# A change to a kernel

A Trainium2 kernel in Tile for eight cores. Each change is traced through the code before it is run; then its result is given, and at the end why.

## The inputs

From the reference program:

~~~python
D_MODEL = 1024
BATCH = 1
SEQ = 512
DEPTH = 1
N_META = 16
BLOCK_Q = 128
EPS = 1e-6
ROPE_THETA = 10000.0
ATT_HEADS = 8
Q_LORA = 256
KV_LORA = 128
QK_NOPE = 64
QK_ROPE = 32
V_HEAD = 64
D_ATT = ATT_HEADS * V_HEAD
D_CONV = D_MODEL - D_ATT
CONV_WIDTH = 3
D_MIX = D_ATT + D_CONV
IN_COLS = Q_LORA + KV_LORA + QK_ROPE + 3 * D_CONV
PEER_HEADS = 8
N_KEYS = 128
N_EXPERTS = N_KEYS * N_KEYS
D_KEY = 256
PEER_TOPK = 16
PEER_BLOCK = 64
kernel_name = 'hymba_mla_shortconv_peer_layer'
_drawn_inputs = setup_float32
def setup_float32(seed: int = 0) -> dict:
    key = jax.random.key(0)
    ks = jax.random.split(key, 24)
    f32 = jnp.float32
    def nrm(k, shape, scale):
        return jax.random.normal(k, shape, f32) * scale
    def gain(k, shape):
        return 1.0 + 0.02 * jax.random.normal(k, shape, f32)
    return {
        'x': nrm(ks[0], (BATCH, SEQ, D_MODEL), 1.0),
        'meta_tokens': nrm(ks[1], (N_META, D_MODEL), 1.0),
        'norm1_g': gain(ks[2], (DEPTH, D_MODEL)),
        'w_in': nrm(ks[3], (DEPTH, D_MODEL, IN_COLS), D_MODEL ** -0.5),
        'q_norm_g': gain(ks[4], (DEPTH, Q_LORA)),
        'w_uq': nrm(ks[5], (DEPTH, Q_LORA, ATT_HEADS * (QK_NOPE + QK_ROPE)), Q_LORA ** -0.5),
        'kv_norm_g': gain(ks[6], (DEPTH, KV_LORA)),
        'w_ukv': nrm(ks[7], (DEPTH, KV_LORA, ATT_HEADS * (QK_NOPE + V_HEAD)), KV_LORA ** -0.5),
        'conv_w': nrm(ks[8], (DEPTH, CONV_WIDTH, D_CONV), CONV_WIDTH ** -0.5),
        'conv_b': nrm(ks[9], (DEPTH, D_CONV), 0.01),
        'attn_out_g': gain(ks[10], (DEPTH, D_ATT)),
        'conv_out_g': gain(ks[11], (DEPTH, D_CONV)),
        'w_out': nrm(ks[12], (DEPTH, D_MIX, D_MODEL), D_MIX ** -0.5),
        'norm2_g': gain(ks[13], (DEPTH, D_MODEL)),
        'peer_w_query': nrm(ks[14], (DEPTH, D_MODEL, PEER_HEADS * D_KEY), D_MODEL ** -0.5),
        'peer_keys1': nrm(ks[15], (DEPTH, N_KEYS, D_KEY // 2), (D_KEY // 2) ** -0.5),
        'peer_keys2': nrm(ks[16], (DEPTH, N_KEYS, D_KEY // 2), (D_KEY // 2) ** -0.5),
        'peer_u': nrm(ks[17], (DEPTH, N_EXPERTS, D_MODEL), D_MODEL ** -0.5),
        'peer_v': nrm(ks[18], (DEPTH, N_EXPERTS, D_MODEL), PEER_HEADS ** -0.5),
        'final_g': gain(ks[19], (D_MODEL,)),
    }
def setup_float32(seed=0):
    import zlib
    import numpy as np
    out = dict(_drawn_inputs(seed))
    spreads = {}
    factors = {'q_norm_g': 3.458,
     'conv_b': 4.998,
     'attn_out_g': 9.913,
     'conv_out_g': 10.423,
     'norm2_g': 9.596,
     'final_g': 8.05}
    for name, (base, spread) in spreads.items():
        noise = np.random.default_rng([zlib.crc32(name.encode()), seed]).standard_normal(out[name].shape)
        drawn = base * np.exp(spread * noise) if base else spread * noise
        out[name] = __import__('jax').numpy.asarray(drawn.astype(out[name].dtype))
    for name, factor in factors.items():
        out[name] = (out[name] * factor).astype(out[name].dtype)
    return out
def setup_inputs():
    return {k: jnp.asarray(v).astype(jnp.bfloat16) for k, v in setup_float32(0).items()}
~~~

## The kernel

This version passes the check below. Parts that the changes do not touch are left out, as marked.

~~~python
from contextlib import ExitStack
import numpy as np
import ml_dtypes
from concourse import mybir
import concourse.bass as bass
BF = mybir.dt.bfloat16
F32 = mybir.dt.float32
U32 = mybir.dt.uint32
A = mybir.AluOpType
AF = mybir.ActivationFunctionType
AX = mybir.AxisListType
GR = [list(range(8))]
ALL = ("core_a", "core_b", "hbm")
EPS = 1e-6
N_PRE = 12
def input_shard_spec():
    return {
        "x": (None, ALL, None),
        "meta_tokens": (ALL, None),
        "w_uq": (None, None, ALL),
        "w_ukv": (None, None, ALL),
        "peer_w_query": (None, None, ALL),
        "peer_u": (None, ALL, None),
        "peer_v": (None, ALL, None),
    }
# ... lines 26 to 50 left out
def kernel(tc, ins, outs):
    nc = tc.nc
    v_, s_, g_, t_ = nc.vector, nc.scalar, nc.gpsimd, nc.tensor
# ... lines 54 to 60 left out
    def bcasts(*jobs):
        with tc.collective(replica_groups=GR, shared_outs=[j[0] for j in jobs], sems=len(jobs)) as cc:
            incs = [cc.remote_dma_broadcast_einops(o, i, remote_sem=sem, **{kind: pat}) for (o, i, pat, kind), sem in zip(jobs, cc.sems)]
            for (o, _, _, _), sem, inc in zip(jobs, cc.sems, incs):
                cc.wait_inc(sem, inc, acquire=[o])
            return cc.triggers[-1]
    def bcast(*job):
        return bcasts(job)
    def after(inst, dep):
        tc.add_manual_dep(inst.ins, dep.ins.name, mybir.DependencyInfo(mybir.DependencyClass.Sync, mybir.DependencyReason.DATA), reason="order")
        return inst
    with ExitStack() as st:
        sb = st.enter_context(tc.sbuf_pool(name="sb", bufs=1))
        ps = st.enter_context(tc.psum_pool(name="ps", bufs=1))
        early = tc.sbuf_pool(name="ea", bufs=1)
        ea = early.__enter__()
        def pt(tag, shape, dt=F32, bufs=1):
            return ps.tile(shape, dt, name="ps_" + tag, tag=tag, bufs=bufs)
        def pm(shape, dt=F32):
            return pt("m", shape, dt, 3)
        xt = ea.tile([66, 1024], BF, name="xt")
        win = ea.tile([128, 8, 512], BF, name="win")
        wsrc = ins["w_in"][0].rearrange("(k p) c -> p k c", p=128)
        g1r = ea.tile([8, 128], BF, name="g1r")
        ident_t = sb.tile([128, 128], BF, name="ident")
        ident = ident_t[:]
        vecr = ea.tile([23, 128], BF, name="vecr")
        warm = ea.tile([128, 512], BF, name="warm")
        def warm_pe(n):
            w = pt("c0", [128, 512])
            for _ in range(n):
                t_.matmul(w[:], warm[:, 0:128], warm[:], start=True, stop=True)
# ... lines 93 to 107 left out
        tk = ea.tile([128, 66], F32, name="tk")
# ... lines 109 to 111 left out
        wuq0 = ea.tile([128, 2, 96], BF, name="wuq0")
        nc.sync.dma_start(out=wuq0[:], in_=ins["w_uq"][0].rearrange("(k p) c -> p k c", p=128))
        wukv0 = ea.tile([128, 128], BF, name="wukv0")
        nc.sync.dma_start(out=wukv0[:], in_=ins["w_ukv"][0])
        tq = ea.tile([128, 512], F32, name="tq")
        nc.sync.dma_start(out=tq[0:64, :], in_=tq_d[:])
        mk = ea.tile([128, 2, 128], BF, name="mk")
        nc.sync.dma_start(out=mk[:], in_=mk_d[:])
        wcv = ea.tile([128, 8, 192], BF, name="wcv")
        for slot, part in ((0, 1), (1, 0), (2, 2)):
            nc.sync.dma_start(out=wcv[:, :, slot * 64:slot * 64 + 64], in_=wsrc[:, :, bass.ds(pid * 64 + (416 + part * 512), 64)])
        cb = sb.tile([128, 6, 128], BF, name="cb")
# ... lines 124 to 126 left out
        wo = ea.tile([128, 8, 1024], BF, name="wo")
        wq = sb.tile([128, 8, 256], BF, name="wq")
        uT = [sb.tile([128, 8, 128], BF, name="uT%d" % i) for i in range(16)]
        vv = sb.tile([128, 16, 1024], BF, name="vv")
        keys0 = sb.tile([128, 2, 128], BF, name="keys0")
        keysT = sb.tile([128, 2, 128], BF, name="keysT")
        fg = sb.tile([16, 1024], BF, name="fg")
        un = [None] * 16
        gate = [None]
        def load(out, in_):
            i_ = nc.sync.dma_start(out=out, in_=in_)
            if gate[0] is not None:
                after(i_, gate[0])
        def load_u(i):
            un[i] = sb.tile([128, 1024], BF, name="un", bufs=10)
            load(un[i][:], ins["peer_u"][0, i * 128:(i + 1) * 128, :])
# ... lines 143 to 145 left out
        sel = selw[:, 96:112]
        iotaA = cb[:, 1:3, :].rearrange("p a (b k) -> p (a b) k", k=16)
        epst = sb.tile([128, 1], F32, name="epst")
        v_.memset(epst[:], EPS)
        onesf = ea.tile([66, 128], F32, name="onesf")
        v_.memset(onesf[:], 1.0)
        o256 = sb.tile([128, 128], BF, name="o256")
        v_.memset(o256[:], 1.0 / 256)
        o128 = sb.tile([128, 128], BF, name="o128")
        v_.memset(o128[:], 1.0 / 128)
        ones = sb.tile([128, 128], BF, name="ones")
        v_.memset(ones[:], 1.0)
        o1024 = sb.tile([128, 128], BF, name="o1024")
        v_.memset(o1024[:], 1.0 / 1024)
        lat = ea.tile([128, 4, 66], BF, name="lat")
        v_.memset(lat[:], 0.0)
        Vt = ea.tile([128, 4, 128], BF, name="Vt")
        Vm = ea.tile([16, 128], BF, name="Vm")
# ... lines 164 to 166 left out
        identf = ea.tile([66, 66], F32, name="identf")
        v_.tensor_copy(out=identf[:], in_=ident[0:66, 0:66])
        h2hi = sb.tile([128, 8, 4, 32], BF, name="h2hi")
        h2lo = sb.tile([128, 8, 4, 32], BF, name="h2lo")
        wkh = ea.tile([128, 128], BF, name="wkh")
        g_.memset(wkh[:], 0.0)
        ek = ea.tile([64, 128], BF, name="ek")
        g_.memset(ek[:], 0.0)
        g_.tensor_copy(out=ek[:, 0:64], in_=ident[0:64, 0:64])
        def rsqrt_(out, in_):
            p = in_.shape[0]
            s_.activation(out, in_, AF.Ln, bias=epst[0:p, :])
            s_.activation(out, out, AF.Exp, scale=-0.5)
        junk = ea.tile([66, 1024], BF, name="junk")
        msq = ea.tile([66, 1], F32, name="msq")
        s_.activation(junk[:], xt[:], AF.Square, scale=1.0 / 32, accum_out=msq[:])
        r1 = ea.tile([66, 1], F32, name="r1")
        rsqrt_(r1[:], msq[:])
        xps = pm([128, 8, 66], BF)
        for k in range(8):
            t_.transpose(xps[:, k, :], xt[:, k * 128:(k + 1) * 128], ident[0:66, 0:66])
        g1p = pt("S01", [128, 8], BF)
        t_.transpose(g1p[:], g1r[:], ident[0:8, 0:8])
        g1 = ea.tile([128, 8], F32, name="g1")
        v_.tensor_copy(out=g1[:], in_=g1p[:])
        warm_pe(2)
        xTg = ea.tile([128, 8, 66], BF, name="xTg")
        v_.tensor_tensor(out=xTg[:], in0=xps[:], in1=g1[:].unsqueeze(2).broadcast_to([128, 8, 66]), op=A.mult)
        def win_fix(h):
            ks = slice(4 * h, 4 * h + 4)
            v_.tensor_copy(out=win[:, ks, 416:448], in_=win[:, ks, 384:416])
            v_.tensor_scalar(out=win[:, ks, 448:464], in0=win[:, ks, 400:416], scalar1=-1.0, scalar2=None, op0=A.mult)
            v_.tensor_copy(out=win[:, ks, 464:480], in_=win[:, ks, 384:400])
            v_.tensor_scalar(out=win[:, ks, 480:496], in0=win[:, ks, 400:416], scalar1=-1.0, scalar2=None, op0=A.mult)
            v_.tensor_copy(out=win[:, ks, 496:512], in_=win[:, ks, 384:400])
        dg = ea.tile([66, 66], F32, name="dg")
        v_.tensor_scalar(out=dg[:], in0=identf[:], scalar1=r1[:], scalar2=None, op0=A.mult)
        win_fix(0)
        rps = pt("S2", [128, 66])
        t_.matmul(rps[:], onesf[:], dg[:], start=True, stop=True)
        rbc = ea.tile([128, 66], F32, name="rbc")
        s_.activation(rbc[:], rps[:], AF.Copy)
        xTr = ea.tile([128, 8, 66], BF, name="xTr")
        s_.activation(xTr[:], xps[:], AF.Copy)
        xn = ea.tile([128, 8, 66], BF, name="xn")
        xng = ea.tile([128, 8, 66], F32, name="xng")
        g_.tensor_tensor(out=xng[:], in0=xTr[:], in1=rbc[:].unsqueeze(1).broadcast_to([128, 8, 66]), op=A.mult)
        g_.tensor_tensor(out=xn[:], in0=xng[:], in1=g1[:].unsqueeze(2).broadcast_to([128, 8, 66]), op=A.mult)
        wqh = ea.tile([128, 2, 128], BF, name="wqh")
        g_.tensor_copy(out=wqh[:, :, 0:32], in_=wuq0[:, :, 64:96])
        g_.tensor_scalar(out=wqh[:, :, 32:48], in0=wuq0[:, :, 80:96], scalar1=-1.0, scalar2=None, op0=A.mult)
        g_.tensor_copy(out=wqh[:, :, 48:64], in_=wuq0[:, :, 64:80])
        g_.tensor_copy(out=wqh[:, :, 64:128], in_=wuq0[:, :, 0:64])
        g_.tensor_copy(out=wkh[:, 64:128], in_=wukv0[:, 0:64])
        win_fix(1)
        lps = pm([128, 4, 66])
        for k in range(8):
            for m in range(4):
                t_.matmul(lps[:, m, :], win[:, k, m * 128:(m + 1) * 128], xTg[:, k, :], start=(k == 0 and m == 0), stop=(k == 7 and m == 3))
        cc_ = ea.tile([128, 4, 66], F32, name="cc_")
        v_.tensor_tensor(out=cc_[:], in0=lps[:], in1=rbc[:].unsqueeze(1).broadcast_to([128, 4, 66]), op=A.mult)
        sq = ea.tile([128, 3, 66], BF, name="sq")
        s_.activation(sq[:], cc_[:, 0:3, :], AF.Square)
        sps = pt("S01", [128, 2, 66])
        t_.matmul(sps[:, 0, :], o256[:], sq[:, 0, :], start=True, stop=False)
        t_.matmul(sps[:, 0, :], o256[:], sq[:, 1, :], start=False, stop=True)
        t_.matmul(sps[:, 1, :], o128[:], sq[:, 2, :], start=True, stop=True)
        rs = ea.tile([128, 2, 66], F32, name="rs")
        rsqrt_(rs[:], sps[:])
        vps = pt("S2", [128, 23], BF)
        t_.transpose(vps[:], vecr[:], ident[0:23, 0:23])
        vec = sb.tile([128, 23], F32, name="vec")
        v_.tensor_copy(out=vec[:], in_=vps[:])
        kt1 = ea.tile([64, 66], F32, name="kt1")
        kt2 = ea.tile([64, 66], F32, name="kt2")
        v_.tensor_tensor(out=kt1[:], in0=cc_[0:64, 3, :], in1=tk[0:64, :], op=A.mult)
        v_.tensor_tensor(out=kt2[:], in0=cc_[64:128, 3, :], in1=tk[64:128, :], op=A.mult)
        v_.tensor_tensor(out=lat[0:64, 3, :], in0=kt1[:], in1=kt2[:], op=A.add)
        for c in range(3):
            v_.scalar_tensor_tensor(out=lat[:, c, :], in0=cc_[:, c, :], scalar=vec[:, c:c + 1], in1=rs[:, c // 2, :], op0=A.mult, op1=A.mult)
        warm_pe(8)
        latA = ea.tile([128, 8, 4, 66], BF, name="latA")
        xA = ea.tile([128, 8, 8, 66], BF, name="xA")
        gate[0] = bcasts((latA[:], lat[:], "R p c t -> S p R c t", "repeat"), (xA[:], xn[:], "R p c t -> S p R c t", "repeat"))
        load(cb[:], cb_d[:])
        for q4 in range(4):
            for hf in range(2):
                load(wo[64 * hf:64 * hf + 64, 2 * q4:2 * q4 + 2, :],
                     ins["w_out"][0, 512 * hf:512 * hf + 512, :].rearrange("(r p) c -> p r c", p=64)[:, 2 * q4:2 * q4 + 2, :])
        load(keys0[:, 0, :], ins["peer_keys1"][0])
        load(keys0[:, 1, :], ins["peer_keys2"][0])
# ... lines 258 to 260 left out
        iotaX = sb.tile([128, 128, 16], BF, name="iotaX")
        g_.memset(h2hi[:], 0.0)
        g_.memset(h2lo[:], 0.0)
        g_.tensor_copy(out=iotaX[:], in_=iota.unsqueeze(2).broadcast_to([128, 128, 16]))
        cA = pt("c0", [128, 512])
        cB = pt("c1", [128, 512])
        def conv_k(k):
            t_.matmul(cA[:], wcv[:, k, 0:128], xA[:, :, k, 0:64], start=(k == 0), stop=(k == 7))
            t_.matmul(cB[0:64, :], wcv[:, k, 128:192], xA[:, :, k, 0:64], start=(k == 0), stop=(k == 7))
        scale = float(96 ** -0.5)
        qps = pm([128, 512])
        for k in range(2):
            t_.matmul(qps[:], wqh[:, k, :], latA[:, :, k, 0:64], start=(k == 0), stop=(k == 1))
        qT = ea.tile([128, 512], BF, name="qT")
        v_.tensor_tensor(out=qT[:], in0=qps[:], in1=tq[:], op=A.mult)
        kT = ea.tile([128, 528], BF, name="kT")
        kp1 = pm([128, 512])
        kp2 = pt("S3", [128, 16])
        t_.matmul(kp1[:], wkh[:], latA[:, :, 2, 0:64], start=True, stop=False)
        t_.matmul(kp1[:], ek[:], latA[0:64, :, 3, 0:64], start=False, stop=True)
# ... lines 281 to 284 left out
        ckm = ea.tile([128, 16], BF, name="ckm")
        v_.tensor_copy(out=ckm[:].rearrange("p (r t) -> p r t", r=8), in_=latA[:, :, 2, 64:66])
        vps1 = pm([128, 4, 64])
        for r in range(8):
            t_.matmul(vps1[64 * (r % 2):64 * (r % 2) + 64, r // 2, :], latA[:, r, 2, 0:64], wukv0[:, 64:128], start=True, stop=True)
        s01 = pt("S01", [128, 512])
        s2 = pt("S2", [128, 512])
        s3 = pt("S3", [128, 512])
        sreg = [s01[:, 0:128], s01[:, 128:384], s2[:, 0:384], s3[:]]
        qs = [qT[:, qt * 128:(qt + 1) * 128] for qt in range(4)]
        for qt in range(4):
            t_.matmul(s01[:, 384 + 16 * qt:400 + 16 * qt], qs[qt], kT[:, 512:528], start=True, stop=True)
        for qt in range(4):
# ... lines 298 to 302 left out
            t_.matmul(dst, ident, maskq, start=False, stop=True)
        vps2 = pm([16, 64])
        t_.matmul(vps2[:], ckm[:], wukv0[:, 64:128], start=True, stop=True)
        s_.activation(Vt[:, :, 0:64], vps1[:], AF.Copy)
        s_.activation(Vm[:, 0:64], vps2[:], AF.Copy)
        dm = ea.tile([128, 4, 128], BF, name="dm")
        mx = ea.tile([128, 4], F32, name="mx")
        mxm = ea.tile([128, 4], F32, name="mxm")
        nmx = ea.tile([128, 4], F32, name="nmx")
        pay = ea.tile([128, 8, 64], BF, name="pay")
        lz = ea.tile([64, 512], F32, name="lz")
        def rowmax(qt):
            v_.reduce_max(out=mx[:, qt:qt + 1], in_=sreg[qt], axis=AX.X)
        def negmax(qt):
            c_ = slice(qt, qt + 1)
            v_.tensor_scalar(out=nmx[:, c_], in0=mx[:, c_], scalar1=mxm[:, c_], scalar2=-1.0, op0=A.max, op1=A.mult)
        def diag(qt):
            v_.tensor_scalar(out=dm[:, qt, :], in0=ident, scalar1=nmx[:, qt:qt + 1], scalar2=None, op0=A.mult)
        v_.reduce_max(out=mxm[:], in_=s01[:, 384:448].rearrange("p (a b) -> p a b", a=4), axis=AX.X)
        rowmax(0)
        rowmax(1)
# ... lines 324 to 334 left out
        def probs(qt):
            n = (qt + 1) * 128
            sT = pm([128, 512])
            om = sT[0:16, n:n + 128] if qt < 3 else s01[0:16, 0:128]
            for kt in range(qt + 1):
                o = sT[:, kt * 128:(kt + 1) * 128]
# ... lines 341 to 346 left out
            pT = ea.tile([128, n], BF, name="pT%d" % qt)
            pTm = ea.tile([16, 128], BF, name="pTm%d" % qt)
# ... lines 349 to 351 left out
        def values(qt):
            po, pT, pTm = pr[qt]
            t_.matmul(po, Vm[:], pTm[:], start=True, stop=False)
            for kt in range(qt + 1):
                t_.matmul(po, Vt[:, kt, :], pT[:, kt * 128:(kt + 1) * 128], start=False, stop=(kt == qt))
        def zinv(qt):
            z_ = lz[:, qt * 128:(qt + 1) * 128]
            s_.activation(z_, pr[qt][0][64:128, :], AF.Ln)
            s_.activation(z_, z_, AF.Exp, scale=-1.0)
        def attn_out(qt):
            v_.tensor_tensor(out=pay[0:64, 2 * qt:2 * qt + 2, :], in0=pr[qt][0][0:64, :].rearrange("p (s t) -> p s t", s=2),
                             in1=lz[:, qt * 128:(qt + 1) * 128].rearrange("p (s t) -> p s t", s=2), op=A.mult)
# ... lines 364 to 382 left out
        us = ea.tile([128, 514], F32, name="us")
# ... lines 384 to 388 left out
        zf = ea.tile([128, 514], F32, name="zf")
        z = zf[64:128, :]
        v_.tensor_tensor(out=z[:, 0:2], in0=cB[64:128, 0:2], in1=us[64:128, 0:2], op=A.mult)
        v_.tensor_tensor(out=z[:, 2:514], in0=cA[0:64, :], in1=us[0:64, 2:514], op=A.mult)
        cvf = ea.tile([128, 512], F32, name="cvf")
# ... lines 394 to 396 left out
        zinv(2)
        v_.tensor_scalar(out=cva, in0=z[:, 2:514], scalar1=cw(2), scalar2=cw(3), op0=A.mult, op1=A.add)
        attn_out(2)
        v_.scalar_tensor_tensor(out=cva, in0=z[:, 1:513], scalar=cw(1), in1=cva, op0=A.mult, op1=A.add)
        values(3)
        zinv(3)
        v_.scalar_tensor_tensor(out=cva, in0=z[:, 0:512], scalar=cw(0), in1=cva, op0=A.mult, op1=A.add)
        attn_out(3)
        v_.tensor_tensor(out=pay[64:128, :, :].rearrange("p s t -> p (s t)"), in0=cA[64:128, :], in1=cva, op=A.mult)
        rcv = ea.tile([128, 8, 64], BF, name="rcv")
        bcast(rcv[:], pay[:], "R p S f -> S p R f", "rearrange")
        ups = {}
        def trans_pe(i, tag="m"):
            ups[i] = pt(tag, [128, 8, 128], BF, 3 if tag == "m" else 1)
            for k in range(8):
                t_.transpose(ups[i][:, k, :], un[i][:, k * 128:(k + 1) * 128], ident)
        def trans_cp(i, eng):
            if eng is v_:
                v_.tensor_copy(out=uT[i][:], in_=ups[i][:])
            else:
                s_.activation(uT[i][:], ups[i][:], AF.Copy)
        def trans(i, eng, tag="m"):
            trans_pe(i, tag)
            trans_cp(i, eng)
        for i in range(5):
            trans(i, (v_, s_)[i % 2])
        sqm = ea.tile([128, 8, 64], BF, name="sqm")
        s_.activation(sqm[:], rcv[:], AF.Square)
        atg = ea.tile([128, 8, 64], F32, name="atg")
        v_.tensor_tensor(out=atg[:], in0=rcv[:], in1=vec[:, 7:15].unsqueeze(2).broadcast_to([128, 8, 64]), op=A.mult)
        mps = pm([128, 64])
        for k in range(8):
            t_.matmul(mps[:], blk, sqm[:, k, :], start=(k == 0), stop=(k == 7))
        warm_pe(3)
        rsm = ea.tile([128, 64], F32, name="rsm")
        rsqrt_(rsm[:], mps[:])
        mix = ea.tile([128, 8, 64], BF, name="mix")
        v_.tensor_tensor(out=mix[:], in0=atg[:], in1=rsm[:].unsqueeze(1).broadcast_to([128, 8, 64]), op=A.mult)
        wps = pm([128, 8, 64])
        for m in range(8):
            for k in range(8):
                t_.matmul(wps[:, m, :], wo[:, k, m * 128:(m + 1) * 128], mix[:, k, :], start=(k == 0), stop=(k == 7))
        trans_pe(5, "S3")
        trans_pe(6, "c1")
        h2 = ea.tile([128, 8, 64], F32, name="h2")
        v_.tensor_tensor(out=h2[:], in0=wps[:], in1=xTr[:, :, 0:64], op=A.add)
        sq2 = ea.tile([128, 8, 64], BF, name="sq2")
        s_.activation(sq2[:], h2[:], AF.Square)
        hg = ea.tile([128, 8, 64], F32, name="hg")
        v_.tensor_tensor(out=hg[:], in0=h2[:], in1=vec[:, 15:23].unsqueeze(2).broadcast_to([128, 8, 64]), op=A.mult)
        nps = pt("S2", [128, 64])
        for k in range(8):
            t_.matmul(nps[:], o1024[:], sq2[:, k, :], start=(k == 0), stop=(k == 7))
        rs2 = ea.tile([128, 64], F32, name="rs2")
        rsqrt_(rs2[:], nps[:])
        X2, x2 = [], []
        for hf in range(2):
            x2.append(ea.tile([128, 4, 64], BF, name="x2_%d" % hf))
            v_.tensor_tensor(out=x2[hf][:], in0=hg[:, 4 * hf:4 * hf + 4, :], in1=rs2[:].unsqueeze(1).broadcast_to([128, 4, 64]), op=A.mult)
            X2.append(sb.tile([128, 8, 4, 64], BF, name="X2_%d" % hf))
        gate[0] = bcasts(*((X2[hf][:], x2[hf][:], "R p k t -> S p R k t", "repeat") for hf in range(2)))
        X2k = lambda k: X2[k // 4][:, :, k % 4, :]
        h2c = h2[:].rearrange("p m (c t) -> p m c t", c=4)
        v_.tensor_copy(out=h2hi[:, :, :, 0:16], in_=h2c)
        v_.tensor_tensor(out=h2lo[:, :, :, 0:16], in0=h2c, in1=h2hi[:, :, :, 0:16], op=A.subtract)
        kps = pt("S01", [128, 2, 128], BF)
        for h in range(2):
            t_.transpose(kps[:, h, :], keys0[:, h, :], ident)
        v_.tensor_copy(out=keysT[:], in_=kps[:])
# ... lines 466 to 469 left out
        hT = sb.tile([128, 1024], F32, name="hT")
        for h in range(2):
            hps = pt(("c0", "S2")[h], [128, 512])
            for q in range(4):
                for j, part in enumerate((h2hi, h2lo)):
                    t_.matmul(hps[:, q * 128:(q + 1) * 128], part[:, 4 * h + q].rearrange("p c t -> p (c t)"), ident, start=(q == 0 and j == 0), stop=(q == 3 and j == 1))
            if h:
                v_.tensor_copy(out=hT[:, 512:1024], in_=hps[:])
            else:
                s_.activation(hT[:, 0:512], hps[:], AF.Copy)
        crit.__exit__(None, None, None)
        for i in range(N_PRE, 16):
            load_u(i)
        for i in range(16):
            load(vv[:, i, :], ins["peer_v"][0, i * 128:(i + 1) * 128, :])
        load(fg[:], ins["final_g"][:].unsqueeze(0).broadcast_to([16, 1024]))
        early.__exit__(None, None, None)
        wk = st.enter_context(tc.sbuf_pool(name="wk", bufs=2, reuse_waits="tile"))
        actg = [wk.tile([128, 4, 512], BF, name="act%d" % g, bufs=1) for g in range(4)]
        qT2 = wk.tile([128, 2, 4, 128], BF, name="qT2", bufs=1)
        hks, obs, oas, Gr, yrs = {}, {}, {}, {}, {}
        def queries():
            qp = [pm([128, 512]) for _ in range(2)]
            a0 = pm([128, 512])
            for ks in (range(0, 4), range(4, 8)):
                for h in range(2):
                    for k in ks:
                        t_.matmul(qp[h][:], wq[:, k, h * 128:(h + 1) * 128], X2k(k), start=(k == 0), stop=(k == 7))
                m1(0, a0, ks)
            for h in range(2):
                qo = qT2[:, h].rearrange("p c (r t) -> p r c t", r=8)
                qi = qp[h][:].rearrange("p (r c t) -> p r c t", r=8, c=4)
                if h:
                    v_.tensor_copy(out=qo, in_=qi)
                else:
                    s_.activation(qo, qi, AF.Copy)
        def scores(c):
            sp = pm([128, 256])
            for h in range(2):
                t_.matmul(sp[:, h * 128:(h + 1) * 128], qT2[:, h, c, :], keysT[:, h, :], start=True, stop=True)
            sc = wk.tile([128, 2, 128], F32, name="sc%d" % c, bufs=1)
            s_.activation(sc[:].rearrange("p a b -> p (a b)"), sp[:], AF.Copy)
            return sc
        def topk(c, sc):
            v16 = wk.tile([128, 2, 16], F32, name="v16")
            i16 = wk.tile([128, 2, 16], U32, name="i16")
            rep = wk.tile([128, 2, 128], F32, name="rep", bufs=1)
            for h in range(2):
                v_.max(out=v16[:, h, 0:8], in_=sc[:, h, :])
                v_.max_index(out=i16[:, h, 0:8], in_max=v16[:, h, 0:8], in_values=sc[:, h, :])
                v_.match_replace(out=rep[:, h, :], in_to_replace=v16[:, h, 0:8], in_values=sc[:, h, :], imm_value=-3e38)
                v_.max(out=v16[:, h, 8:16], in_=rep[:, h, :])
                v_.max_index(out=i16[:, h, 8:16], in_max=v16[:, h, 8:16], in_values=rep[:, h, :])
            cand = wk.tile([128, 16, 16], F32, name="cand", bufs=1)
            v_.tensor_tensor(out=cand[:], in0=v16[:, 0, :].unsqueeze(2).broadcast_to([128, 16, 16]),
                             in1=v16[:, 1, :].unsqueeze(1).broadcast_to([128, 16, 16]), op=A.add)
            candf = cand[:].rearrange("p a b -> p (a b)")
            best = wk.tile([128, 16], F32, name="best")
            fl = wk.tile([128, 16], U32, name="fl")
            rep2 = wk.tile([128, 256], F32, name="rep2", bufs=1)
            v_.max(out=best[:, 0:8], in_=candf)
            v_.max_index(out=fl[:, 0:8], in_max=best[:, 0:8], in_values=candf)
            v_.match_replace(out=rep2[:], in_to_replace=best[:, 0:8], in_values=candf, imm_value=-3e38)
            v_.max(out=best[:, 8:16], in_=rep2[:])
            v_.max_index(out=fl[:, 8:16], in_max=best[:, 8:16], in_values=rep2[:])
            nb = wk.tile([128, 1], F32, name="nb")
            zz = wk.tile([128, 1], F32, name="zz")
            th = wk.tile([128, 16], F32, name="th")
            th1 = wk.tile([128, 16], F32, name="th1")
            ex = wk.tile([128, 16], F32, name="ex")
            v_.tensor_scalar(out=nb[:], in0=best[:, 0:1], scalar1=-0.5, scalar2=None, op0=A.mult)
            s_.activation(th[:], best[:], AF.Tanh, scale=0.5, bias=nb[:])
            ab = wk.tile([128, 2, 16], U32, name="ab")
            v_.tensor_scalar(out=ab[:, 0, :], in0=fl[:], scalar1=4, scalar2=None, op0=A.logical_shift_right)
            v_.tensor_scalar(out=ab[:, 1, :], in0=fl[:], scalar1=15, scalar2=None, op0=A.bitwise_and)
            abf = wk.tile([128, 2, 16], BF, name="abf")
            v_.tensor_copy(out=abf[:], in_=ab[:])
            i16f = wk.tile([128, 2, 16], BF, name="i16f")
            v_.tensor_copy(out=i16f[:], in_=i16[:])
            oh = wk.tile([128, 2, 16, 16], BF, name="oh", bufs=1)
            for h in range(2):
                v_.tensor_tensor(out=oh[:, h], in0=abf[:, h, :].unsqueeze(1).broadcast_to([128, 16, 16]), in1=iotaA, op=A.is_equal)
            v_.tensor_tensor(out=oh[:], in0=oh[:], in1=i16f[:].unsqueeze(3).broadcast_to([128, 2, 16, 16]), op=A.mult)
            exg = wk.tile([128, 3, 16], BF, name="exg")
            ef = wk.tile([128, 2, 16], F32, name="ef")
            v_.reduce_sum(out=ef[:], in_=oh[:].rearrange("p h a k -> p h k a"), axis=AX.X)
            v_.tensor_copy(out=exg[:, 0:2, :], in_=ef[:])
            v_.tensor_scalar(out=th1[:], in0=th[:], scalar1=-1.0, scalar2=1.0, op0=A.mult, op1=A.add)
            v_.reciprocal(out=th1[:], in_=th1[:])
            v_.scalar_tensor_tensor(out=ex[:], in0=th[:], scalar=1.0, in1=th1[:], op0=A.add, op1=A.mult)
            v_.reduce_sum(out=zz[:], in_=ex[:], axis=AX.X)
            v_.reciprocal(out=zz[:], in_=zz[:])
            v_.tensor_scalar(out=exg[:, 2, :], in0=ex[:], scalar1=zz[:], scalar2=None, op0=A.mult)
            return exg
        def send(exg):
            er = wk.tile([16, 3, 8, 16], BF, name="er")
            bcast(er[:], exg[:], "R (S p) a k -> S p a R k", "rearrange")
            return er
        def onehots(c, er):
            hp = pt("S01", [128, 3, 16], BF)
            for a in range(3):
                t_.transpose(hp[:, a, :], er[:, a].rearrange("p h k -> p (h k)"), ident[0:16, 0:16])
            hk = wk.tile([128, 3, 16], BF, name="hk")
            v_.tensor_copy(out=hk[:], in_=hp[:])
            ob = wk.tile([128, 128, 16], BF, name="ob", bufs=1)
            oa = wk.tile([128, 128, 16], BF, name="oa", bufs=1)
            bc = lambda a: hk[:, a, :].unsqueeze(1).broadcast_to([128, 128, 16])
            v_.tensor_tensor(out=ob[:], in0=iotaX[:], in1=bc(1), op=A.is_equal)
            v_.tensor_tensor(out=oa[:], in0=iotaX[:], in1=bc(0), op=A.is_equal)
            v_.tensor_tensor(out=oa[:], in0=oa[:], in1=bc(2), op=A.mult)
            return ob, oa
        def gates(c, ob, oa):
            Gs = wk.tile([128, 8, 16, 16], BF, name="Gs")
            for q4 in range(4):
                gp = pt(("S2", "S3", "c0", "c1")[q4], [128, 4, 128])
                for q in range(4):
                    tt = q4 * 4 + q
                    t_.matmul(gp[:, q, :], ob[:, :, tt], oa[:, :, tt], start=True, stop=True)
                s_.activation(Gs[:, :, :, q4 * 4:q4 * 4 + 4].rearrange("p s i t -> p t s i"), gp[:].rearrange("p t (s i) -> p t s i", s=8), AF.Copy)
            gr = wk.tile([128, 8, 16, 16], BF, name="gr%d" % c, bufs=1)
            bcast(gr[:].rearrange("p r i t -> p r (i t)"), Gs[:].rearrange("p r i t -> p r (i t)"), "R p S f -> S p R f", "rearrange")
            return gr
        def m1(i, ap_=None, ks=range(8)):
            if ap_ is None:
                ap_ = pm([128, 512])
            for k in ks:
                t_.matmul(ap_[:], uT[i][:, k, :], X2k(k), start=(k == 0), stop=(k == 7))
            if 7 in ks:
                return s_.activation(actg[i // 4][:, i % 4, :], ap_[:], AF.Gelu_apprx_tanh)
        def gated(c):
            GA = []
            for g in range(4):
                ga = wk.tile([128, 4, 8, 16], BF, name="GA%d" % g)
                v_.tensor_tensor(out=ga[:], in0=Gr[c][:, :, 4 * g:4 * g + 4, :].rearrange("p r i t -> p i r t"),
                                 in1=actg[g][:].rearrange("p i (r t) -> p i r t", r=8)[:, :, :, c * 16:(c + 1) * 16], op=A.mult)
                GA.append(ga)
            return GA
        def m2_mm(GA, op_, hs, ii=range(16)):
            for i in ii:
                for h in hs:
                    t_.matmul(op_[h], GA[i // 4][:, i % 4].rearrange("p r t -> p (r t)"), vv[:, i, h * 512:(h + 1) * 512], start=(i == 0), stop=(i == 15))
        def m2_out(c):
            return [pm([128, 512])[:] for h in range(2)] if c % 2 == 0 else [pt("c%d" % h, [128, 512])[:] for h in range(2)]
        def m2(c, GA, mid=None):
            op_ = m2_out(c)
            m2_mm(GA, op_, (0, 1), range(8))
            if mid:
                mid()
            m2_mm(GA, op_, (0, 1), range(8, 16))
            y = wk.tile([128, 1024], BF, name="y")
            s_.activation(y[:, 0:512], op_[0], AF.Copy)
            v_.tensor_copy(out=y[:, 512:1024], in_=op_[1])
            yr = wk.tile([128, 1024], BF, name="yr")
            bcast(yr[:], y[:], "R (S p) f -> S (R p) f", "rearrange")
            return [yr[:, 0:512], yr[:, 512:1024]]
        def m2_half(c, GA, op_, h):
            m2_mm(GA, op_, (h,))
            y = wk.tile([128, 512], BF, name="yh%d" % h, bufs=1)
            s_.activation(y[:, 0:256], op_[h][:, 0:256], AF.Copy)
            v_.tensor_copy(out=y[:, 256:512], in_=op_[h][:, 256:512])
            yr = wk.tile([128, 512], BF, name="yrh%d" % h, bufs=1)
            bcast(yr[:], y[:], "R (S p) f -> S (R p) f", "rearrange")
            return yr[:]
        def resid(c, h):
            fp = pt(("S01", "S2")[h], [16, 512])
            for q in range(4):
                m = h * 4 + q
                o = fp[:, q * 128:(q + 1) * 128]
                t_.matmul(o, h2hi[:, m, c, 0:16], ident, start=(q == 0), stop=False)
                t_.matmul(o, h2lo[:, m, c, 0:16], ident, start=False, stop=False)
            return fp
        def reduce_(c, h, fp, yr, ss):
            t_.matmul(fp[:], sel[:, 0:16], yr, start=False, stop=True)
            fj = wk.tile([16, 512], BF, name="fj", bufs=1)
            s_.activation(fj[:], fp[:], AF.Square, scale=1.0 / 32, accum_out=ss[:, h:h + 1])
        def prescale(fp, f0):
            v_.tensor_tensor(out=f0[:, 0:512], in0=fp[:, 0:512], in1=fg[:, 0:512], op=A.mult)
            return f0[:, 0:512]
        def finish(c, f0, fp, ss):
            rf = wk.tile([16, 1], F32, name="rf")
            v_.tensor_tensor(out=rf[:], in0=ss[:, 0:1], in1=ss[:, 1:2], op=A.add)
            rsqrt_(rf[:], rf[:])
            of = wk.tile([16, 1024], BF, name="of", bufs=1)
            s_.activation(of[:, 0:512], f0, AF.Copy, scale=rf[:])
            v_.scalar_tensor_tensor(out=of[:, 512:1024], in0=fp, scalar=rf[:], in1=fg[:, 512:1024], op0=A.mult, op1=A.mult)
            oall = wk.tile([128, 1024], BF, name="oall")
            bcast(oall[:], of[:], "R p f -> S (R p) f", "repeat")
            dst = outs[0][0].rearrange("(r c t) d -> c r t d", r=8, c=4)[c]
            nc.sync.dma_start(out=dst, in_=oall[:])
        def final(c, yr):
            ss = wk.tile([16, 2], F32, name="ss")
            f = wk.tile([16, 1024], F32, name="f", bufs=1)
            rows = slice(32 * c, 32 * c + 16)
            for h in range(2):
                fp = pt(("S01", "S2")[h], [128, 512])
                t_.matmul(fp[:], selw[:, 96 - 32 * c:224 - 32 * c], yr[h], start=True, stop=True)
                cols = slice(h * 512, (h + 1) * 512)
                v_.tensor_tensor(out=f[:, cols], in0=fp[rows, :], in1=hT[rows, cols], op=A.add)
                fj = wk.tile([16, 512], BF, name="fj", bufs=1)
                s_.activation(fj[:], f[:, cols], AF.Square, scale=1.0 / 32, accum_out=ss[:, h:h + 1])
            finish(c, prescale(f, f), f[:, 512:1024], ss)
        with tc.manual_schedule(engines={mybir.EngineType.PE, mybir.EngineType.DVE}):
            queries()
            scs = [scores(c) for c in range(4)]
            er, oh, yr = {}, {}, {}
            er[0] = send(topk(0, scs[0]))
            er[1] = send(topk(1, scs[1]))
            trans(N_PRE, s_, "c1")
            for i in range(1, 16):
                if N_PRE <= i < 15:
                    trans(i + 1, s_, "c1")
                last_gelu = m1(i)
                if i == 5:
                    oh[0] = onehots(0, er[0])
                    ex2 = topk(2, scs[2])
                if i == 8:
                    Gr[0] = gates(0, *oh[0])
                    er[2] = send(ex2)
                    oh[1] = onehots(1, er[1])
                    ex3 = topk(3, scs[3])
                if i == 12:
                    Gr[1] = gates(1, *oh[1])
                    er[3] = send(ex3)
                    oh[2] = onehots(2, er[2])
            after(s_.preload_act_table_set("natural_log_exp_and_others"), last_gelu)
            GA = gated(0)
            Gr[2] = gates(2, *oh[2])
            oh[3] = onehots(3, er[3])
            def mid():
                Gr[3] = gates(3, *oh[3])
            yr[0] = m2(0, GA, mid)
            yr[1] = m2(1, gated(1))
            final(0, yr[0])
            yr[2] = m2(2, gated(2))
            final(1, yr[1])
            GA, op_ = gated(3), m2_out(3)
            y0 = m2_half(3, GA, op_, 0)
            final(2, yr[2])
            y1 = m2_half(3, GA, op_, 1)
            ss = wk.tile([16, 2], F32, name="ss")
            fp0 = resid(3, 0)
            reduce_(3, 0, fp0, y0, ss)
            f0 = prescale(fp0, wk.tile([16, 1024], F32, name="f", bufs=1))
# ... lines 713 to 716 left out
~~~

## The check

Each version is built for the chip and then run in the instruction-level simulator with its race detector on. The run must end, and the outputs must be finite and agree with the reference within bounds. A version can fail by a data race, a semaphore race, a deadlock, NaN or inf, wrong values, a read of memory that it has not written, or a refusal by the build. The simulator fills memory that was never written with NaN and refuses most reads of bytes that still belong to an earlier tile. Tile gives a tile its slot at its first write; tiles of one tag take their slots in the order in which the code first writes them, while other ready work may be reordered; a deadlock over slots is found when the kernel is built.

## Change 1, to the kernel above

~~~diff
--- before.py
+++ after.py
@@ -510,72 +510,83 @@
             sc = wk.tile([128, 2, 128], F32, name="sc%d" % c, bufs=1)
             s_.activation(sc[:].rearrange("p a b -> p (a b)"), sp[:], AF.Copy)
             return sc
-        def topk(c, sc):
-            v16 = wk.tile([128, 2, 16], F32, name="v16")
-            i16 = wk.tile([128, 2, 16], U32, name="i16")
-            rep = wk.tile([128, 2, 128], F32, name="rep", bufs=1)
-            for h in range(2):
-                v_.max(out=v16[:, h, 0:8], in_=sc[:, h, :])
-                v_.max_index(out=i16[:, h, 0:8], in_max=v16[:, h, 0:8], in_values=sc[:, h, :])
-                v_.match_replace(out=rep[:, h, :], in_to_replace=v16[:, h, 0:8], in_values=sc[:, h, :], imm_value=-3e38)
-                v_.max(out=v16[:, h, 8:16], in_=rep[:, h, :])
-                v_.max_index(out=i16[:, h, 8:16], in_max=v16[:, h, 8:16], in_values=rep[:, h, :])
-            cand = wk.tile([128, 16, 16], F32, name="cand", bufs=1)
-            v_.tensor_tensor(out=cand[:], in0=v16[:, 0, :].unsqueeze(2).broadcast_to([128, 16, 16]),
-                             in1=v16[:, 1, :].unsqueeze(1).broadcast_to([128, 16, 16]), op=A.add)
+        def together(*chains):
+            chains = list(chains)
+            while chains:
+                for ch in list(chains):
+                    if next(ch, None) is None:
+                        chains.remove(ch)
+        v16, i16 = {}, {}
+        def top_a(c, h):
+            sc = scs[c][:, h, :]
+            if h == 0:
+                v16[c] = wk.tile([128, 2, 16], F32, name="v16")
+                i16[c] = wk.tile([128, 2, 16], U32, name="i16")
+            v, i = v16[c], i16[c]
+            yield v_.max(out=v[:, h, 0:8], in_=sc)
+            yield v_.max_index(out=i[:, h, 0:8], in_max=v[:, h, 0:8], in_values=sc)
+            yield v_.match_replace(out=sc, in_to_replace=v[:, h, 0:8], in_values=sc, imm_value=-3e38)
+            yield v_.max(out=v[:, h, 8:16], in_=sc)
+            yield v_.max_index(out=i[:, h, 8:16], in_max=v[:, h, 8:16], in_values=sc)
+        def top_b(c, exg):
+            v16_, i16_ = v16[c], i16[c]
+            cand = wk.tile([128, 16, 16], F32, name="cand")
+            yield v_.tensor_tensor(out=cand[:], in0=v16_[:, 0, :].unsqueeze(2).broadcast_to([128, 16, 16]),
+                                   in1=v16_[:, 1, :].unsqueeze(1).broadcast_to([128, 16, 16]), op=A.add)
             candf = cand[:].rearrange("p a b -> p (a b)")
             best = wk.tile([128, 16], F32, name="best")
             fl = wk.tile([128, 16], U32, name="fl")
-            rep2 = wk.tile([128, 256], F32, name="rep2", bufs=1)
-            v_.max(out=best[:, 0:8], in_=candf)
-            v_.max_index(out=fl[:, 0:8], in_max=best[:, 0:8], in_values=candf)
-            v_.match_replace(out=rep2[:], in_to_replace=best[:, 0:8], in_values=candf, imm_value=-3e38)
-            v_.max(out=best[:, 8:16], in_=rep2[:])
-            v_.max_index(out=fl[:, 8:16], in_max=best[:, 8:16], in_values=rep2[:])
+            i16f = wk.tile([128, 2, 16], BF, name="i16f")
+            yield v_.max(out=best[:, 0:8], in_=candf)
+            yield v_.tensor_copy(out=i16f[:], in_=i16_[:])
+            yield v_.max_index(out=fl[:, 0:8], in_max=best[:, 0:8], in_values=candf)
+            yield v_.match_replace(out=candf, in_to_replace=best[:, 0:8], in_values=candf, imm_value=-3e38)
+            yield v_.max(out=best[:, 8:16], in_=candf)
+            yield v_.max_index(out=fl[:, 8:16], in_max=best[:, 8:16], in_values=candf)
             nb = wk.tile([128, 1], F32, name="nb")
             zz = wk.tile([128, 1], F32, name="zz")
             th = wk.tile([128, 16], F32, name="th")
             th1 = wk.tile([128, 16], F32, name="th1")
             ex = wk.tile([128, 16], F32, name="ex")
-            v_.tensor_scalar(out=nb[:], in0=best[:, 0:1], scalar1=-0.5, scalar2=None, op0=A.mult)
+            yield v_.tensor_scalar(out=nb[:], in0=best[:, 0:1], scalar1=-0.5, scalar2=None, op0=A.mult)
             s_.activation(th[:], best[:], AF.Tanh, scale=0.5, bias=nb[:])
             ab = wk.tile([128, 2, 16], U32, name="ab")
-            v_.tensor_scalar(out=ab[:, 0, :], in0=fl[:], scalar1=4, scalar2=None, op0=A.logical_shift_right)
-            v_.tensor_scalar(out=ab[:, 1, :], in0=fl[:], scalar1=15, scalar2=None, op0=A.bitwise_and)
+            yield v_.tensor_scalar(out=ab[:, 0, :], in0=fl[:], scalar1=4, scalar2=None, op0=A.logical_shift_right)
+            yield v_.tensor_scalar(out=ab[:, 1, :], in0=fl[:], scalar1=15, scalar2=None, op0=A.bitwise_and)
             abf = wk.tile([128, 2, 16], BF, name="abf")
-            v_.tensor_copy(out=abf[:], in_=ab[:])
-            i16f = wk.tile([128, 2, 16], BF, name="i16f")
-            v_.tensor_copy(out=i16f[:], in_=i16[:])
-            oh = wk.tile([128, 2, 16, 16], BF, name="oh", bufs=1)
+            yield v_.tensor_copy(out=abf[:], in_=ab[:])
+            oh = wk.tile([128, 2, 16, 16], BF, name="oh")
             for h in range(2):
-                v_.tensor_tensor(out=oh[:, h], in0=abf[:, h, :].unsqueeze(1).broadcast_to([128, 16, 16]), in1=iotaA, op=A.is_equal)
-            v_.tensor_tensor(out=oh[:], in0=oh[:], in1=i16f[:].unsqueeze(3).broadcast_to([128, 2, 16, 16]), op=A.mult)
-            exg = wk.tile([128, 3, 16], BF, name="exg")
+                yield v_.tensor_tensor(out=oh[:, h], in0=abf[:, h, :].unsqueeze(1).broadcast_to([128, 16, 16]), in1=iotaA, op=A.is_equal)
+            yield v_.tensor_scalar(out=th1[:], in0=th[:], scalar1=-1.0, scalar2=1.0, op0=A.mult, op1=A.add)
+            yield v_.tensor_tensor(out=oh[:], in0=oh[:], in1=i16f[:].unsqueeze(3).broadcast_to([128, 2, 16, 16]), op=A.mult)
+            yield v_.reciprocal(out=th1[:], in_=th1[:])
             ef = wk.tile([128, 2, 16], F32, name="ef")
-            v_.reduce_sum(out=ef[:], in_=oh[:].rearrange("p h a k -> p h k a"), axis=AX.X)
-            v_.tensor_copy(out=exg[:, 0:2, :], in_=ef[:])
-            v_.tensor_scalar(out=th1[:], in0=th[:], scalar1=-1.0, scalar2=1.0, op0=A.mult, op1=A.add)
-            v_.reciprocal(out=th1[:], in_=th1[:])
-            v_.scalar_tensor_tensor(out=ex[:], in0=th[:], scalar=1.0, in1=th1[:], op0=A.add, op1=A.mult)
-            v_.reduce_sum(out=zz[:], in_=ex[:], axis=AX.X)
-            v_.reciprocal(out=zz[:], in_=zz[:])
-            v_.tensor_scalar(out=exg[:, 2, :], in0=ex[:], scalar1=zz[:], scalar2=None, op0=A.mult)
-            return exg
-        def send(exg):
-            er = wk.tile([16, 3, 8, 16], BF, name="er")
+            yield v_.reduce_sum(out=ef[:], in_=oh[:].rearrange("p h a k -> p h k a"), axis=AX.X)
+            yield v_.scalar_tensor_tensor(out=ex[:], in0=th[:], scalar=1.0, in1=th1[:], op0=A.add, op1=A.mult)
+            yield v_.tensor_copy(out=exg[:, 0:2, :], in_=ef[:])
+            yield v_.reduce_sum(out=zz[:], in_=ex[:], axis=AX.X)
+            yield v_.reciprocal(out=zz[:], in_=zz[:])
+            yield v_.tensor_scalar(out=exg[:, 2, :], in0=ex[:], scalar1=zz[:], scalar2=None, op0=A.mult)
+        def choose(c):
+            exg = wk.tile([128, 6, 16], BF, name="exg")
+            together(top_b(c, exg[:, 0:3]), top_b(c + 1, exg[:, 3:6]))
+            er = wk.tile([16, 6, 8, 16], BF, name="er")
             bcast(er[:], exg[:], "R (S p) a k -> S p a R k", "rearrange")
-            return er
-        def onehots(c, er):
+            return [er[:, 0:3], er[:, 3:6]]
+        def columns(er):
             hp = pt("S01", [128, 3, 16], BF)
             for a in range(3):
                 t_.transpose(hp[:, a, :], er[:, a].rearrange("p h k -> p (h k)"), ident[0:16, 0:16])
             hk = wk.tile([128, 3, 16], BF, name="hk")
             v_.tensor_copy(out=hk[:], in_=hp[:])
+            return hk
+        def onehots(hk):
             ob = wk.tile([128, 128, 16], BF, name="ob", bufs=1)
             oa = wk.tile([128, 128, 16], BF, name="oa", bufs=1)
             bc = lambda a: hk[:, a, :].unsqueeze(1).broadcast_to([128, 128, 16])
+            v_.tensor_tensor(out=oa[:], in0=iotaX[:], in1=bc(0), op=A.is_equal)
             v_.tensor_tensor(out=ob[:], in0=iotaX[:], in1=bc(1), op=A.is_equal)
-            v_.tensor_tensor(out=oa[:], in0=iotaX[:], in1=bc(0), op=A.is_equal)
             v_.tensor_tensor(out=oa[:], in0=oa[:], in1=bc(2), op=A.mult)
             return ob, oa
         def gates(c, ob, oa):
@@ -652,7 +663,7 @@
             of = wk.tile([16, 1024], BF, name="of", bufs=1)
             s_.activation(of[:, 0:512], f0, AF.Copy, scale=rf[:])
             v_.scalar_tensor_tensor(out=of[:, 512:1024], in0=fp, scalar=rf[:], in1=fg[:, 512:1024], op0=A.mult, op1=A.mult)
-            oall = wk.tile([128, 1024], BF, name="oall")
+            oall = wk.tile([128, 1024], BF, name="oall", bufs=1)
             bcast(oall[:], of[:], "R p f -> S (R p) f", "repeat")
             dst = outs[0][0].rearrange("(r c t) d -> c r t d", r=8, c=4)[c]
             nc.sync.dma_start(out=dst, in_=oall[:])
@@ -671,34 +682,36 @@
         with tc.manual_schedule(engines={mybir.EngineType.PE, mybir.EngineType.DVE}):
             queries()
             scs = [scores(c) for c in range(4)]
-            er, oh, yr = {}, {}, {}
-            er[0] = send(topk(0, scs[0]))
-            er[1] = send(topk(1, scs[1]))
+            hk, oh, yr = {}, {}, {}
+            together(*(top_a(c, h) for c in (0, 1) for h in range(2)))
+            er01 = choose(0)
+            together(*(top_a(c, h) for c in (2, 3) for h in range(2)))
             trans(N_PRE, s_, "c1")
             for i in range(1, 16):
                 if N_PRE <= i < 15:
                     trans(i + 1, s_, "c1")
                 last_gelu = m1(i)
-                if i == 5:
-                    oh[0] = onehots(0, er[0])
-                    ex2 = topk(2, scs[2])
-                if i == 8:
+                if i == 7:
+                    hk[0], hk[1] = columns(er01[0]), columns(er01[1])
+                    oh[0] = onehots(hk[0])
+                if i == 9:
                     Gr[0] = gates(0, *oh[0])
-                    er[2] = send(ex2)
-                    oh[1] = onehots(1, er[1])
-                    ex3 = topk(3, scs[3])
-                if i == 12:
+                    oh[1] = onehots(hk[1])
+                    er23 = choose(2)
+                if i == 11:
                     Gr[1] = gates(1, *oh[1])
-                    er[3] = send(ex3)
-                    oh[2] = onehots(2, er[2])
+                if i == 14:
+                    hk[2], hk[3] = columns(er23[0]), columns(er23[1])
+                    oh[2] = onehots(hk[2])
             after(s_.preload_act_table_set("natural_log_exp_and_others"), last_gelu)
             GA = gated(0)
-            Gr[2] = gates(2, *oh[2])
-            oh[3] = onehots(3, er[3])
+            def mid():
+                Gr[2] = gates(2, *oh[2])
+                oh[3] = onehots(hk[3])
+            yr[0] = m2(0, GA, mid)
             def mid():
                 Gr[3] = gates(3, *oh[3])
-            yr[0] = m2(0, GA, mid)
-            yr[1] = m2(1, gated(1))
+            yr[1] = m2(1, gated(1), mid)
             final(0, yr[0])
             yr[2] = m2(2, gated(2))
             final(1, yr[1])
~~~

### Trace

1. Hunks in the order of the diff.
   - Hunk 1a: `topk` becomes generators `top_a`, `top_b` run round-robin by `together`. `rep` and `rep2` go, and `match_replace` writes `sc` and `candf` in place. `cand` and `oh` go from one slot to two.
   - Hunk 1b: `send` becomes `choose(c)`: `exg` is [128,6,16], `er` is [16,6,8,16], one broadcast for two chunks. `columns` (PSUM tag S01, tag `hk`) is split from `onehots`, where `oa` is now first written before `ob`.
   - Hunk 2: `oall` has one slot.
   - Hunk 3: the main order moves. `columns`, `onehots`, `gates` and `choose` sit at i = 7, 9, 11, 14. `gates(2)` with `onehots(hk[3])` runs inside `m2(0)`, and `gates(3)` inside `m2(1)`. PSUM tags S2, S3, c0 and c1 are touched there.

2. `together` removes a chain when `next(ch, None) is None`. Could a chain be cut early by a builder that returns None? The kernel already uses a returned instruction in `last_gelu = m1(i)` and `after(...)`, where it reads `.ins`. That shows it for an activation. For vector calls no printed line uses the return value, so this stays a small doubt.
   First round for c = 0, 1: the list is (0,0), (0,1), (1,0), (1,1). Chain (0,0) creates `v16[0]` and `i16[0]` before (0,1) reads `v16[0]`, and (1,0) does so before (1,1). All names are bound in time.

3. In-place replacement: within one chain the order is max, max_index on the old `sc`, `match_replace(out=sc, ..., in_values=sc)`, then max and max_index on the replaced row. The old code read the second eight from `rep`, which held the same values. Each (c, h) owns `sc[:, h, :]`, and nothing reads `scs[c]` later. Input and output coincide exactly and are not shifted, so the partial overlap that the Trainium skill warns of on the VectorE page is absent. Tile orders the read-after-write pairs. The `candf` case is the same.

4. Slots of two-slot tags. `v16[2]` is first written after `choose(0)`, whose `top_b` chains read `v16[0]` and `v16[1]` last; that is earlier on DVE. `best`, `fl`, `th`, `cand`, `oh` and `i16f` have one slot per chain of a pair, and the second pair starts only in `choose(2)`. In `top_b`, `th` is written by ScalarE from `best` and `nb`, both written before it, and the DVE reader `th1` comes later in program order. `hk[2]`, written at i = 14, takes the slot of `hk[0]`, last read at i = 7; `hk[3]` takes that of `hk[1]`, last read at i = 9. No slot is held by a later reader.

5. Shapes of `choose`: `exg[:, 0:3]` and `exg[:, 3:6]` get rows 0:2 and 2 from their chains, so all six rows are written before the broadcast. With a = 6 the pattern "R (S p) a k -> S p a R k" maps 128 = 8 × 16 partitions to `er` [16,6,8,16]. `columns` takes three transposes from `er[:, a]` flattened to [16,128]. The counts fit.

6. Space in bytes per partition: `rep` −1024, `rep2` −1024, `cand` +1024, `oh` +1024, `exg` +192, `er` +1536, `oall` −2048. The net is −320, so the passing layout does not grow.

7. Loop by hand. i = 1 to 6: only `m1`. i = 7: `columns` twice through the single S01 slot. The second transposes wait for the DVE copy of the first, which is earlier on DVE than anything blocked; then `onehots(hk[0])`. i = 9: `gates(0)` reads `oh[0]`, then `onehots(hk[1])` reuses `oa` and `ob` after those matmuls. i = 11: `gates(1)`, with c1 free from `trans(N_PRE, s_, "c1")`. i = 12 to 14: `trans` on c1 again, after the ScalarE copies of `gates(1)`. i = 14: `onehots(hk[2])` after `gates(1)`. Each wait points backwards.

8. `m2(0, GA, mid)`: `m2_out(0)` has c % 2 == 0, so it takes two slots of tag m (three). `mid` runs `gates(2)` over S2, S3, c0, c1, none of which `m2(0)` holds, then `onehots(hk[3])`. `Gr[2]` is set here, before `gated(2)`. The first `mid` is passed as an object before the name is rebound. This call completes.

9. `m2(1, gated(1), mid)`: can `gates(3)` get its banks? `m2_out(1)` has c % 2 == 1 and returns `[pt("c%d" % h, [128, 512])[:] for h in range(2)]`. So `op_[0]` is tag c0 and `op_[1]` is tag c1, each with `bufs=1` by `pt`'s default. `m2_mm(GA, op_, (0, 1), range(8))` writes both, i = 0 with start, and stops at i = 7 with the accumulation open. Then `mid()` calls `gates(3)`.
   - q4 = 0 takes S2 and q4 = 1 takes S3; both can run.
   - q4 = 2 calls `pt("c0", [128, 4, 128])`. Its first matmul needs the only c0 slot, held by `op_[0]`.
   - The accessors of `op_[0]` still to come are the matmuls of `range(8, 16)` and `s_.activation(y[:, 0:256 * 2], op_[0], AF.Copy)`.

10. Correction to the quotation in step 9: the line reads `s_.activation(y[:, 0:512], op_[0], AF.Copy)`. The argument is unchanged: the slot is released only after this read, and this read needs i = 15's stop matmul.

11. Could PE run `range(8, 16)` first and free c0? The block is under `tc.manual_schedule(engines={mybir.EngineType.PE, mybir.EngineType.DVE})`, so PE keeps the written order, and the code writes all of `gates(3)` before `m2_mm(GA, op_, (0, 1), range(8, 16))`. So the c0 matmul waits for a release that follows instructions behind it on the same queue. Tag c1 at q4 = 3 has the same cycle. In the version before, `mid` was given only to `m2(0)`, whose outputs are in tag m, so the cycle did not exist.

12. Remaining: `gated(3)` needs `Gr[3]`, which is set inside the blocked call, so it follows. `oall` with one slot has its reader DMA and next writer ordered by Tile. The lines after `prescale` are left out and are not relied on.

13. Weighing: steps 2 to 8 leave only the doubt on return values, which is slight. The slot cycle in steps 9 to 11 follows from the PE order and the single c0 slot on every schedule. The build is expected to stop on a slot deadlock over c0 during `gates(3)` inside `m2(1)`.

Verdict before the run: it deadlocks (chance of passing: 3 in 100).

### Result

The version deadlocked.

~~~text
concourse.bass_interp.DeadlockException: Deadlock detected!
Tile ps_c0_1531 (needed by I-1532, InstMatmult from kernel.py::598) is waiting for a slot of tag 'c0' of pool 'ps' (bufs=1); all of that tag's slots are held by ps_c0_1500.
If the tiles on a line above must be live at the same time, raise bufs= for their tag or give some of them another tag.
Core 0, ins I-1533, InstMatmult from kernel.py::598 deadlocked waiting for instruction I-1532, InstMatmult from kernel.py::598 to start in instruction I-1533
Core 0, ins I-1534, InstMatmult from kernel.py::598 deadlocked waiting for instruction I-1532, InstMatmult from kernel.py::598 to start in instruction I-1534
Core 0, ins I-1536, InstActivation from kernel.py::599 deadlocked waiting for instruction I-1533, InstMatmult from kernel.py::598 to complete in instruction I-1536
Core 0, ins I-1536, InstActivation from kernel.py::599 deadlocked waiting for instruction I-1535, InstMatmult from kernel.py::598 to complete in instruction I-1536
Core 0, ins I-1536, InstActivation from kernel.py::599 deadlocked waiting for instruction I-1534, InstMatmult 
~~~

## Trying a fix

Steps 9 and 11 found it: `ps_c0_1531`, first written by I-1532 in `gates(3)`, waits for `ps_c0_1500`, which is `op_[0]` of `m2(1)`. The outputs around `mid` need other banks; sending chunk 1 to tag m keeps the new order. The message is cut at its end.

~~~diff
--- before.py
+++ after.py
@@ -621,5 +621,5 @@
                     t_.matmul(op_[h], GA[i // 4][:, i % 4].rearrange("p r t -> p (r t)"), vv[:, i, h * 512:(h + 1) * 512], start=(i == 0), stop=(i == 15))
         def m2_out(c):
-            return [pm([128, 512])[:] for h in range(2)] if c % 2 == 0 else [pt("c%d" % h, [128, 512])[:] for h in range(2)]
+            return [pm([128, 512])[:] for h in range(2)] if c < 3 else [pt("c%d" % h, [128, 512])[:] for h in range(2)]
         def m2(c, GA, mid=None):
             op_ = m2_out(c)
~~~

During `gates(3)` c0 and c1 are then free. Chunks 0, 1 and 2 take six tiles over three m slots; each reuse waits only for an evacuation of an earlier chunk, whose matmuls precede it on PE. Eight banks stay eight. Chunk 3 keeps c0 and c1, after `gates(3)`. The remaining risk is a later fault that the deadlock hid, in the merged broadcast or the generators; it looks small. Chance of passing: 88 in 100.

The patched version passed the check.

The run confirms that chunk 1's outputs in tag m end the deadlock, and the simulator finds no second fault; the patched version was not run on a chip. The patch cures the fault and keeps the new order. It gives up some bank freedom: the second output of `m2(1)` now needs an m slot that `m2(0)` must have evacuated.

## Why change 1 failed

The rule comes from the message and the code: a one-slot tag cannot be asked for again before its holder's last reader when that reader depends on work queued behind the request. Before the change `mid` was given only to `m2(0)`, whose outputs are in tag m. In the three other calls of `gates` the readers of the c0 holder all stand earlier in the code.

On a chip. The build stops while the instructions are being ordered, so no program exists and nothing reaches a chip.

The trace in hindsight. Step 9 decided it, with step 11 giving the PE order; the blocked tag, c0, and the place, the first matmul of the third gate block, agree with the message.

One false step: step 9's quotation "`s_.activation(y[:, 0:256 * 2], op_[0], AF.Copy)`" misquotes; the code has `y[:, 0:512]`, as step 10 corrects.

Recounted and standing: step 6's sum, −1024 − 1024 + 1024 + 1024 + 192 + 1536 − 2048 = −320 bytes, and step 8's two of three m slots.

Step 2's doubt about vector calls returning None is not settled by the message, but the patched version settles it: it differs only in the condition of `m2_out`, so it runs the same `together` and the same chains, and its outputs agreed with the reference.

To carry over. When a callback is moved into the middle of an open accumulation, list the PSUM tags of both for that call's arguments (here the parity of c), and check that, while PE keeps program order, the callback needs no slot of a tag whose slots are all held by the open sum. A tag with one slot, such as c0, is the plainest case.
